# A change to a kernel

A Trainium2 kernel in raw Bass. Each change is traced through the code before it is run; then its result is given, and at the end why.

## The inputs

From the reference program:

~~~python
D_MODEL = 1024
BATCH = 1
SEQ = 512
DEPTH = 1
N_BRANCH = 4
MIX_WIDTH = D_MODEL // N_BRANCH
EPS = 1e-6
Q_BLOCK = 128
A_HEAD_DIM = 64
A_HEADS = MIX_WIDTH // A_HEAD_DIM
IDX_HEADS = 8
IDX_DIM = 32
TOPK_MAX = 256
POOL_WINDOWS = (2, 4, 8, 16)
POOL_GROUPS = len(POOL_WINDOWS)
POOL_GROUP_DIM = MIX_WIDTH // POOL_GROUPS
GMLP_CHUNK = 128
GMLP_GROUPS = 4
GMLP_GROUP_DIM = MIX_WIDTH // GMLP_GROUPS
SB_HEAD_DIM = 64
SB_HEADS = MIX_WIDTH // SB_HEAD_DIM
D_FF = ((8 * D_MODEL + 3 * 256 - 1) // (3 * 256)) * 256
SPLIT_SIZES = (
    MIX_WIDTH, MIX_WIDTH, MIX_WIDTH,
    IDX_HEADS * IDX_DIM,
    IDX_DIM,
    IDX_HEADS,
    MIX_WIDTH,
    MIX_WIDTH, MIX_WIDTH,
    MIX_WIDTH, MIX_WIDTH, MIX_WIDTH,
    N_BRANCH * D_MODEL,
)
D_IN = sum(SPLIT_SIZES)
kernel_name = "hybrid_gated_dsa_pool_gmlp_stickbreak"
_drawn_inputs = setup_inputs
def setup_inputs(seed: int = 0) -> dict:
    key = jax.random.key(seed)
    ks = jax.random.split(key, 17)
    f32 = jnp.float32
    def nrm(k, shape, s):
        return jax.random.normal(k, shape, f32) * s
    return {
        "x": nrm(ks[0], (BATCH, SEQ, D_MODEL), 1.0),
        "mix_norm": 1.0 + nrm(ks[1], (DEPTH, D_MODEL), 0.05),
        "w_in": nrm(ks[2], (DEPTH, D_MODEL, D_IN), D_MODEL ** -0.5),
        "attn_q_norm": 1.0 + nrm(ks[3], (DEPTH, A_HEAD_DIM), 0.05),
        "attn_k_norm": 1.0 + nrm(ks[4], (DEPTH, A_HEAD_DIM), 0.05),
        "pool_w": nrm(ks[5], (DEPTH, POOL_GROUPS, POOL_GROUP_DIM, POOL_GROUP_DIM), POOL_GROUP_DIM ** -0.5),
        "pool_scale": 1.0 + nrm(ks[6], (DEPTH, MIX_WIDTH), 0.05),
        "gmlp_norm": 1.0 + nrm(ks[7], (DEPTH, MIX_WIDTH), 0.05),
        "gmlp_w_s": nrm(ks[8], (DEPTH, GMLP_GROUPS, GMLP_CHUNK, GMLP_CHUNK), GMLP_CHUNK ** -0.5),
        "gmlp_b": 1.0 + nrm(ks[9], (DEPTH, GMLP_GROUPS, GMLP_CHUNK), 0.1),
        "w_branch": nrm(ks[10], (DEPTH, N_BRANCH, MIX_WIDTH, D_MODEL), MIX_WIDTH ** -0.5),
        "w_out": nrm(ks[11], (DEPTH, D_MODEL, D_MODEL), D_MODEL ** -0.5),
        "ffn_norm": 1.0 + nrm(ks[12], (DEPTH, D_MODEL), 0.05),
        "w_ffn_gate": nrm(ks[13], (DEPTH, D_MODEL, D_FF), D_MODEL ** -0.5),
        "w_ffn_up": nrm(ks[14], (DEPTH, D_MODEL, D_FF), D_MODEL ** -0.5),
        "w_ffn_down": nrm(ks[15], (DEPTH, D_FF, D_MODEL), D_FF ** -0.5),
    }
def setup_inputs(seed=0):
    import zlib
    import numpy as np
    out = dict(_drawn_inputs(seed))
    spreads = {}
    factors = {'attn_q_norm': 8.0,
     'attn_k_norm': 8.0,
     'gmlp_norm': 5.109,
     'pool_scale': 3.996,
     'gmlp_b': 2.821,
     'ffn_norm': 3.755}
    for name, (base, spread) in spreads.items():
        noise = np.random.default_rng([zlib.crc32(name.encode()), seed]).standard_normal(out[name].shape)
        drawn = base * np.exp(spread * noise) if base else spread * noise
        out[name] = __import__('jax').numpy.asarray(drawn.astype(out[name].dtype))
    for name, factor in factors.items():
        out[name] = (out[name] * factor).astype(out[name].dtype)
    return out
~~~

## The kernel

This version passes the check below. Parts that the changes do not touch are left out, as marked.

~~~python
from contextlib import ExitStack
import concourse.bass as bass
from concourse import mybir
ALU = mybir.AluOpType
ACT = mybir.ActivationFunctionType
AX = mybir.AxisListType
F32 = mybir.dt.float32
F32R = mybir.dt.float32r
BF16 = mybir.dt.bfloat16
P = 128
EPS = 1e-6
TOPK = 128
POOL_WINDOWS = (2, 4, 8, 16)
PAD = POOL_WINDOWS[-1]
HEADS = 4
HEAD_DIM = 64
# ... lines 17 to 22 left out
def hybrid_layer(nc, x, mix_norm, w_in, attn_q_norm, attn_k_norm, pool_w, pool_scale, gmlp_norm,
                 gmlp_w_s, gmlp_b, w_branch, w_out, ffn_norm, w_ffn_gate, w_ffn_up, w_ffn_down, out):
    _, SEQ, D = x.shape
    N_BRANCH, MIX = w_branch.shape[1:3]
    D_FF = w_ffn_gate.shape[2]
    TT = SEQ // P
    KT = D // P
    MT = MIX // P
    CW = 256
    CT = CW // P
    CHUNK = KT * CW
    HALF = D // 2
    KC = CHUNK // HALF
    SCALE = float(HEAD_DIM) ** -0.5
    assert SEQ == 512 and D == 1024 and MIX == 256 and TT * P == SEQ
    widths = [MIX, MIX, MIX, IDX_HEADS * IDX_DIM, IDX_DIM, IDX_HEADS, MIX, MIX, MIX, MIX, MIX, MIX]
    names = ["aq", "ak", "av", "iq", "ik", "iw", "pin", "gu", "gv", "sq", "sk", "sv"]
# ... lines 40 to 44 left out
    chunks.append(("rows", in_cols(w_in, col["ik"], P), KT, P, "ik"))
    chunks.append(("rows", in_cols(w_in, col["iq"]), KT, CW, "iq"))
    for n in ("aq", "ak", "av", "gv"):
        chunks.append(("toks", in_cols(w_in, col[n]), KT, CW, n))
    for n in ("gu", "pin", "sq", "sk"):
        chunks.append(("rows", in_cols(w_in, col[n]), KT, CW, n))
# ... lines 51 to 53 left out
    for m, n in enumerate(BRANCHES):
        for q in range(D // CW):
            chunks.append(("rows", in_cols(w_in, col["gl"] + n * D + q * CW), KT, CW, ("gate", m, q)))
        chunks.append(("proj", w_branch[0, n].rearrange("(k p) d -> p k d", p=P), MT, D, m))
    def acc_chunks(w, k0, nk, group):
        for half in range(2):
            for k in range(0, nk, KC):
                kn = min(KC, nk - k)
                src = w[0, (k0 + k) * P:(k0 + k + kn) * P, half * HALF:(half + 1) * HALF]
                chunks.append(("acc", src.rearrange("(k p) d -> p k d", p=P), kn, HALF,
# ... lines 64 to 67 left out
    PAIRS = [(D_FF // CW + 1) // 2, D_FF // CW // 2]
# ... lines 69 to 79 left out
    for kind, _, _, cols, _ in chunks:
        fill_at.append(f)
        f += {"rows": cols // P, "toks": 2, "proj": KT, "acc": 0, "ffn": CT}[kind]
    fill_at.append(f)
    with ExitStack() as ctx:
        top = [(nc.sbuf_base + 63) // 64 * 64]
        def place(name, shape, dt=F32, at=None):
            size = 4
            for n in shape[1:]:
                size *= n
            if at is None:
                at = top[0]
                top[0] += (size + 63) // 64 * 64
            return nc.alloc_sbuf_tensor_at(name, shape, dt, offset=at)
        def sem(name):
            return ctx.enter_context(nc.semaphore(name))
        KB = 1024
        VECS = KT + 2 * MT + 2
        NORMS = 2 * TT * HEADS + TT
        X0 = top[0]
        x_sb = place("x_sb", [P, TT, D])
        gv = place("gv", [P, TT, MIX], at=X0)
        gu = place("gu", [P, MT, SEQ], at=X0 + 4 * KB)
        mixed = place("mixed", [P, MT, SEQ], at=X0 + 8 * KB)
        sv = place("sv", [P, TT, MIX], at=X0 + 12 * KB)
        h_hi = place("h_hi", [P, KT, SEQ], F32R)
        h_lo = place("h_lo", [P, KT, SEQ], F32R)
# ... lines 107 to 109 left out
        L0 = top[0]
        gates = place("gates", [P, KT, SEQ])
        merged = place("merged", [P, KT, SEQ])
        o_hi = place("o_hi", [P, 3, MT, SEQ], F32R)
        o_lo = place("o_lo", [P, 3, MT, SEQ], F32R)
        act_junk = place("act_junk", [P, 2, D], at=L0)
        dve_junk = place("dve_junk", [P, 2, D], at=L0 + 20 * KB)
        qk = place("qk", [P, 2, TT, MIX], at=L0)
        iq_hi = place("iq_hi", [P, 2, SEQ], F32R, at=L0 + 32 * KB)
        iq_lo = place("iq_lo", [P, 2, SEQ], F32R, at=L0 + 36 * KB)
        sq_tmp = place("sq_tmp", [P, TT, MIX], at=L0 + 8 * KB)
        PW = PAD + SEQ
        pin = place("pin", [P, MT, PW], at=L0 + 12 * KB)
        s2 = place("s2", [P, MT, PW], at=L0 + 12 * KB + 8 * PW)
        s4 = place("s4", [P, MT, PW], at=L0 + 12 * KB + 16 * PW)
        s8 = place("s8", [P, 1, PW], at=L0 + 12 * KB + 24 * PW)
        s16 = place("s16", [P, 1, PW], at=L0 + 12 * KB + 28 * PW)
        h2 = place("h2", [P, TT, D], at=L0)
# ... lines 128 to 139 stand in the diff
        score = place("score", [P, 9 * P])
        S0 = top[0]
        iq_stack = place("iq_stack", [P, IDX_HEADS, SEQ], F32R, at=X0)
        ik_stack = place("ik_stack", [P, SEQ], F32R)
        ikw = place("ikw", [P, SEQ])
        top[0] = S0 + 8 * KB
        relu = place("relu", [P, 4, SEQ])
        stick_buf = place("stick", [P, 1280], at=S0)
        stick_lo = place("stick_lo", [P, 1280], F32R, at=S0)
        beta = place("beta", [P, 1280], at=S0 + 5 * KB)
        stick_hi = place("stick_hi", [P, 1280], F32R, at=S0 + 10 * KB)
        prob = place("prob", [P, HEADS, SEQ], at=S0)
        probT = place("probT", [P, HEADS, SEQ], at=S0 + 8 * KB)
# ... lines 153 to 159 left out
        causal = place("causal", [P, SEQ])
        vrow = place("vrow", [VECS, P])
        vcol = place("vcol", [P, VECS])
        ws = place("ws", [P, 4, P], at=S0 + 12 * KB)
        wsT = place("wsT", [P, 4, P])
        gb = place("gb", [P, MT, P])
        pw = place("pw", [P, MT, HEAD_DIM])
        iw = place("iw", [P, TT, IDX_HEADS])
        ramp = place("ramp", [P, MT, PAD])
        window = place("window", [P, MT])
        inv_window = place("inv_window", [P, MT])
# ... lines 171 to 178 left out
        top_logit = place("top_logit", [P, HEADS])
        neg_top = place("neg_top", [P, HEADS])
        total = place("total", [P, HEADS])
        inv_total = place("inv_total", [P, HEADS])
        assert top[0] <= nc.sbuf_usable_end, (top[0], nc.sbuf_usable_end)
        MIXN, PSC, GMN, QN, KN = 0, KT, KT + MT, KT + 2 * MT, KT + 2 * MT + 1
        bank = [ctx.enter_context(nc.psum_tensor(f"bank{i}", [P, 512], F32)) for i in range(8)]
        def acc_bank(a):
            return bank[2 + a % 6]
        names = """raw0 raw1 hi_ready lo_ready acc_chunks filled taken0 taken1
            x0 x1s x2 x3 vec_in ws_in gb_in pw_in gain_in x_back const_made corr_made tril_made
# ... lines 190 to 196 stand in the diff
            tail_filled beta_ready sb_out
            bias_ready logits_filled biased_ready prob_summed prob_ready prob_turned
            probT_ready attn_out proj_added mg_hi_ready mg_lo_ready
            acc_filled x1_taken h2_scaled h2_turned h2_hi_ready h2_lo_ready
            a_hi_ready a_lo_ready stored""".split()
        S = {n: sem(n) for n in names}
        taken = [S["taken0"], S["taken1"]]
        raw_ready = [S["raw0"], S["raw1"]]
        x_ready = [S["x0"], S["x1s"], S["x2"], S["x3"]]
        hi_ready, lo_ready, filled = S["hi_ready"], S["lo_ready"], S["filled"]
        block = ctx.enter_context(nc.Block())
        O_DONE = (2, 4, 8, 10)
# ... lines 209 to 212 left out
        def wait_taken(eng, f):
            eng.wait_ge(taken[f % 2], f // 2 + 1)
# ... lines 215 to 217 left out
        def wait_used(eng, c):
            kind, _, _, _, what = chunks[c]
            if kind != "acc":
                eng.wait_ge(filled, fill_at[c + 1])
            elif what[3]:
                eng.wait_ge(S["acc_filled"], TT * (what[0] + 1))
# ... lines 224 to 226 left out
        def _(sp):
            for t in range(TT):
                sp.dma_start(x_sb[:, t, :], x[0, t * P:(t + 1) * P, :]).then_inc(x_ready[t], 16)
            def load(c):
                _, src, nk, cols, _ = chunks[c]
                if c >= 2:
                    sp.wait_ge(lo_ready, c - 1)
                dst = raw[:, c % 2, 0:nk * cols].rearrange("p (k c) -> p k c", c=cols)
                sp.dma_start(dst, src).then_inc(raw_ready[c % 2], 16)
            load(0)
            sp.dma_start(vrow[0:KT, :], mix_norm[0].rearrange("(k p) -> k p", p=P)).then_inc(S["vec_in"], 16)
            sp.dma_start(vrow[PSC:PSC + MT, :], pool_scale[0].rearrange("(k p) -> k p", p=P)).then_inc(S["vec_in"], 16)
            sp.dma_start(vrow[GMN:GMN + MT, :], gmlp_norm[0].rearrange("(k p) -> k p", p=P)).then_inc(S["vec_in"], 16)
# ... lines 240 to 242 left out
            for c in range(1, MIXER_CHUNKS):
# ... lines 244 to 251 left out
                if c == 26:
                    sp.wait_ge(S["o_lo_ready"], O_DONE[2])
# ... lines 254 to 257 left out
            for part, pairs in enumerate(PAIRS):
                at = part_at[part]
                with sp.Fori(0, pairs) as i:
                    for s, w in enumerate((w_ffn_gate, w_ffn_up)):
                        sp.wait_ge(lo_ready, 2 * i + (at + s - 1))
                        src = w[0][:, bass.ds((i + part * PAIRS[0]) * CW, CW)].rearrange("(k p) c -> p k c", p=P)
                        dst = raw[:, (at + s) % 2, :].rearrange("p (k c) -> p k c", c=CW)
                        sp.dma_start(dst, src).then_inc(raw_ready[(at + s) % 2], 16)
                for c in range(down_at[part], part_at[1] if part == 0 else NC):
                    load(c)
            for tile in range(2 * TT):
                half, t = tile // TT, tile % TT
                sp.wait_ge(S["x1_taken"], 4 * TT + tile + 1)
                sp.dma_start(out[0, t * P:(t + 1) * P, half * HALF:(half + 1) * HALF],
                             x_sb[:, t, half * HALF:(half + 1) * HALF]).then_inc(S["stored"], 16)
            sp.wait_ge(S["stored"], 16 * 2 * TT)
        @block.gpsimd
        def _(pool):
            steps = [0]
            def link(ins):
# ... lines 278 to 283 stand in the diff
            link(pool.memset(identb[:, :], 0.0))
            pool.affine_select(out=identb[:, :], in_=identb[:, :], compare_op=ALU.not_equal, fill=1.0, base=0,
                               pattern=[[-1, P]], channel_multiplier=1).then_inc(S["const_made"], 1)
            link(pool.memset(later[:, :], 0.0))
            pool.affine_select(out=later[:, :], in_=later[:, :], compare_op=ALU.is_gt, fill=MASKED, base=0,
                               pattern=[[1, P]], channel_multiplier=-1).then_inc(S["const_made"], 1)
            pool.memset(neg_one[:, :], -1.0).then_inc(S["const_made"], 1)
            link(pool.memset(neg_tri[:, :], -1.0))
            pool.affine_select(out=neg_tri[:, :], in_=neg_tri[:, :], compare_op=ALU.is_ge, fill=0.0, base=0,
                               pattern=[[-1, P]], channel_multiplier=1).then_inc(S["const_made"], 1)
            link(pool.memset(causal[:, :], 0.0))
            diag = causal[:, SEQ - P:SEQ]
            pool.affine_select(out=diag, in_=diag, compare_op=ALU.is_ge, fill=OUTSIDE, base=0,
                               pattern=[[-1, P]], channel_multiplier=1).then_inc(S["const_made"], 1)
            pool.dma_start(ws[:, :, :], gmlp_w_s[0].rearrange("g t s -> t g s")).then_inc(S["ws_in"], 16)
            for g in range(4):
# ... lines 300 to 305 stand in the diff
            link(pool.iota(ramp[:, :, :], pattern=[[0, MT], [1, PAD]], base=1, channel_multiplier=0,
                      allow_small_or_imprecise_dtypes=True))
            for g, w in enumerate(POOL_WINDOWS):
                rows = slice((g % 2) * 64, (g % 2) * 64 + 64)
                link(pool.memset(window[rows, g // 2:g // 2 + 1], float(w)))
                link(pool.memset(inv_window[rows, g // 2:g // 2 + 1], 1.0 / w))
            for i in range(MT):
                last = pool.tensor_scalar(ramp[:, i, :], ramp[:, i, :], window[:, i:i + 1], None, ALU.min)
            last.then_inc(S["corr_made"], 1)
            link(pool.memset(pin[:, :, 0:PAD], 0.0))
            wait_chunk_taken(pool, 7)
            link(pool.tensor_tensor(s2[:, :, 1:PW], pin[:, :, 1:PW], pin[:, :, 0:PW - 1], ALU.add))
            link(pool.tensor_tensor(s4[:, :, 3:PW], s2[:, :, 3:PW], s2[:, :, 1:PW - 2], ALU.add))
# ... lines 319 to 324 stand in the diff
                    wait_taken(pool, fill_at[PROJ_AT[m]] + d)
                    if m > 1:
                        pool.wait_ge(S["proj_added"], y + 1 - KT)
                    pool.tensor_tensor(merged[:, d, :], merged[:, d, :], two[:, y % 2, :], ALU.add)\
                        .then_inc(S["proj_added"], 1)
        @block.scalar
        def _(act):
            nact = nc.scalar
            steps = [0]
            def link(ins):
                steps[0] += 1
                ins.then_inc(S["act_step"], 1)
# ... lines 337 to 353 left out
            take_root(slice(0, TT))
            split(0)
            act.wait_ge(S["rstd_ready"], 1)
            nact.activation(x_sb[:, TT - 1, :], x_sb[:, TT - 1, :], ACT.Copy, scale=rstd[:, TT - 1:TT])\
# ... lines 358 to 360 left out
            for k in range(KT):
                act.wait_ge(S["h_turned"], k + 1)
                nact.activation(h_hi[:, k, :], bank[2 + k % 6][:, :], ACT.Copy, scale=vcol[:, MIXN + k:MIXN + k + 1])\
                    .then_inc(S["h_hi_ready"], 1)
            def stack_high(queries, src, heads, scale):
                for x in range(2):
                    own = slice(64 * x, 64 * x + 64)
                    for rows in (slice(0, 64), slice(64, 128)) if queries else (own,):
                        ins = nact.activation((q_stack if queries else k_stack)[rows, heads(x), :], src[own], ACT.Copy,
                                              scale=scale)
                ins.then_inc(S["q_hi_ready" if queries else "k_hi_ready"], 1)
            def evac(c):
                kind, _, _, _, what = chunks[c]
                for f in range(fill_at[c], fill_at[c + 1]):
# ... lines 375 to 379 left out
                    if what == "ik":
# ... lines 381 to 386 left out
                    if what == "iq":
                        nact.activation(iq_hi[:, j, :], wide, ACT.Copy).then_inc(S["iq_hi_ready"], 1)
                        continue
                    if what in ("aq", "ak"):
                        ins = nact.activation(qk[:, int(what == "ak"), 2 * j:2 * j + 2, :], toks, ACT.Copy)
                    elif what == "av":
                        ins = nact.activation(av[:, 2 * j:2 * j + 2, :], toks, ACT.Copy)
                    elif what == "gv":
                        ins = nact.activation(gv[:, 2 * j:2 * j + 2, :], toks, ACT.Gelu_apprx_tanh)
                    elif what == "gu":
                        ins = nact.activation(gu[:, j, :], wide, ACT.Gelu_apprx_tanh)
                    elif what == "pin":
                        ins = nact.activation(pin[:, j, PAD:PW], wide, ACT.Copy)
                    elif what in ("sq", "sk"):
                        stack_high(what == "sq", b, lambda x: 2 * j + x, SCALE if what == "sq" else 1.0)
                        continue
                    elif what == "sv":
                        ins = nact.activation(sv[:, 2 * j:2 * j + 2, :], toks, ACT.Copy)
                    else:
                        _, m, q = what
# ... lines 407 to 410 left out
                        ins = nact.activation(gates[:, CT * q + j, :], wide, ACT.Sigmoid)
                    ins.then_inc(taken[f % 2], 1)
# ... lines 413 to 420 left out
            def turned_qk(which):
                for pair in range(2):
# ... lines 423 to 425 left out
                    nact.activation((qT, kT)[which][:, pair, :], bank[2 + 2 * which + pair][:, :], ACT.Copy,
                                    scale=vcol[:, v:v + 1]).then_inc(S["qk_evac"], 1)
            def softplus(h):
# ... lines 429 to 436 left out
                link(nact.activation(stick_buf[:, :], stick_buf[:, :], ACT.Exp, scale=-1.0))
# ... lines 438 to 442 left out
            def breaking(h):
                act.wait_ge(S["tail_filled"], h + 1)
                if h >= 1:
                    act.wait_ge(S["sb_out"], h)
# ... lines 447 to 449 left out
            def stick_out(h):
                act.wait_ge(S["sb_out"], h + 1)
                r = slice(64 * (h % 2), 64 * (h % 2) + 64)
# ... lines 453 to 468 left out
            def out_parts(filled_sem, count, branch, b0, scale):
                for i in range(MT):
                    act.wait_ge(filled_sem, count)
                    s = {} if scale is None else {"scale": vcol[:, scale + i:scale + i + 1]}
                    nact.activation(o_hi[:, O_SET[branch], i, :], bank[b0 + i][:, :], ACT.Copy, **s)\
                        .then_inc(S["o_hi_ready"], 1)
            def slot(c):
# ... lines 476 to 484 left out
                if c == 5:
                    take_root(slice(0, NORMS))
                if c == 7:
# ... lines 488 to 490 left out
                    for i in range(MT):
# ... lines 492 to 514 left out
            for c in range(MIXER_CHUNKS):
                if c + 1 < MIXER_CHUNKS and not split_early(c + 1):
                    split(c + 1)
                if chunks[c][0] in ("rows", "toks"):
# ... lines 519 to 521 left out
                if c == D_SLOT + HEADS + 1:
                    act.wait_ge(S["sb_filled"], HEADS)
                    for queries, src in ((True, qT), (False, kT)):
                        stack_high(queries, src, lambda x: slice(x, HEADS, 2), 1.0)
# ... lines 526 to 530 left out
            def h2_high(t):
                for half in range(2):
                    act.wait_ge(S["h2_turned"], 2 * t + half + 1)
                    ks = slice(half * KT // 2, (half + 1) * KT // 2)
# ... lines 535 to 548 left out
            take_root(slice(0, 1))
            square(TT + 1)
            take_root(slice(1, 2))
# ... lines 552 to 556 left out
            take_root(slice(2, TT))
            h2_high(2)
            h2_high(3)
            for part, pairs in enumerate(PAIRS):
                at, f0 = part_at[part], fill_at[part_at[part]]
                wait_used(act, at - 1)
                with act.Fori(0, pairs) as i:
                    for s in range(2):
# ... lines 565 to 568 left out
                        for j in range(CT):
                            f = f0 + CT * s + j
                            if s == 0:
                                act.wait_ge(filled, 2 * CT * i + (f + 1))
                                act.wait_ge(taken[f % 2], CT * i + f // 2)
                                nact.activation(two[:, j, :], bank[f % 2][:, :], ACT.Silu).then_inc(taken[f % 2], 1)
                            else:
                                act.wait_ge(taken[f % 2], CT * i + (f // 2 + 1))
# ... lines 577 to 582 left out
        def _(dve):
            vec = nc.vector
            steps = [0]
            def link(ins):
                steps[0] += 1
                ins.then_inc(S["dve_step"], 1)
# ... lines 589 to 594 left out
            def split_half(c, second):
                n = chunks[c][2] * chunks[c][3] // 2
                part = slice(n * second, n * (second + 1))
                dve.wait_ge(hi_ready, c + 1)
                ins = vec.tensor_tensor(w_lo[:, c % 2, part], raw[:, c % 2, part], w_hi[:, c % 2, part].bitcast(F32),
                                        ALU.subtract)
                ins.then_inc(lo_ready if second else S["dve_step"], 1)
# ... lines 602 to 613 left out
            for t in (1, 3):
                dve.wait_ge(x_ready[t], 16)
                link(vec.tensor_tensor_reduce(out=dve_junk[:, t // 2, :], in0=x_sb[:, t, :], in1=x_sb[:, t, :],
                                              scale=1.0, scalar=0.0, op0=ALU.mult, op1=ALU.add,
# ... lines 618 to 620 left out
            inverse_root(slice(0, TT))
# ... lines 622 to 624 left out
            split(0)
            for k in range(KT):
                dve.wait_ge(S["h_hi_ready"], k + 1)
                vec.scalar_tensor_tensor(out=h_lo[:, k, :], in0=bank[2 + k % 6][:, :],
                                         scalar=vcol[:, MIXN + k:MIXN + k + 1], in1=h_hi[:, k, :].bitcast(F32),
                                         op0=ALU.mult, op1=ALU.subtract).then_inc(S["h_lo_ready"], 1)
            def constants():
                dve.wait_ge(S["const_made"], 5)
                vec.tensor_copy(one_r[:, :], neg_one[:, :])
                vec.tensor_copy(tri_r[:, :], neg_tri[:, :]).then_inc(S["signs_ready"], 1)
                dve.wait_ge(S["corr_made"], 1)
# ... lines 636 to 646 stand in the diff
                        ins = vec.tensor_tensor(k_stack[other, heads(x), :], src[own],
                                                k_stack[own, heads(x), :].bitcast(F32), ALU.subtract)
                return ins
            def indexer(b):
                w = P * (b + 1)
                acc = score[:, score_at[b]:score_at[b] + w]
                for h in range(IDX_HEADS):
                    n = IDX_HEADS * (b - 1) + h
                    dve.wait_ge(S["relu_ready"], n + 1)
                    if h > 0:
                        dve.wait_ge(S["relu_used"], n)
                    vec.scalar_tensor_tensor(out=acc, in0=relu[:, n % 4, 0:w], scalar=iw[:, b, h:h + 1],
                                             in1=causal[:, SEQ - w:SEQ] if h == 0 else acc,
# ... lines 660 to 682 left out
            def norm_scale():
                inverse_root(slice(0, NORMS))
                link(vec.tensor_scalar(rstd[:, 0:16], rstd[:, 0:16], SCALE, None, ALU.mult))
# ... lines 686 to 692 left out
            def gate_mixed():
# ... lines 694 to 696 left out
                for i in range(MT):
# ... lines 698 to 703 left out
                for i in range(MT):
                    dve.wait_ge(S["o_hi_ready"], i + 1)
                    vec.tensor_tensor(o_lo[:, O_SET[0], i, :], mixed[:, i, :], o_hi[:, O_SET[0], i, :].bitcast(F32),
                                      ALU.subtract).then_inc(S["o_lo_ready"], 1)
            def pool_means():
                dve.wait_ge(S["windows_summed"], 1)
                tiles = ((s2, 0, 0), (s4, 0, 1), (s8, 0, 0), (s16, 0, 1))
                for g, (s, i, up) in enumerate(tiles):
                    r = slice(64 * up, 64 * up + 64)
                    link(vec.tensor_tensor(s[r, i, PAD:2 * PAD], s[r, i, PAD:2 * PAD], ramp[r, g // 2, :], ALU.mult))
                for g, (s, i, up) in enumerate(tiles):
                    r = slice(64 * up, 64 * up + 64)
# ... lines 716 to 719 left out
            def out_parts(branch, b0, scale):
                for i in range(MT):
                    dve.wait_ge(S["o_hi_ready"], O_DONE[branch] - MT + i + 1)
                    hi = o_hi[:, O_SET[branch], i, :].bitcast(F32)
                    lo = o_lo[:, O_SET[branch], i, :]
                    if scale is None:
                        ins = vec.tensor_tensor(lo, bank[b0 + i][:, :], hi, ALU.subtract)
                    else:
                        ins = vec.scalar_tensor_tensor(out=lo, in0=bank[b0 + i][:, :],
                                                       scalar=vcol[:, scale + i:scale + i + 1], in1=hi,
                                                       op0=ALU.mult, op1=ALU.subtract)
                    ins.then_inc(S["o_lo_ready"], 1)
# ... lines 732 to 742 left out
            def stick_out(h):
                dve.wait_ge(S["o_hi_ready"], O_DONE[1] + h + 1)
                r = slice(64 * (h % 2), 64 * (h % 2) + 64)
                vec.tensor_tensor(o_lo[r, O_SET[2], h // 2, :], bank[2 + 3 * (h % 2)][r, :],
                                  o_hi[r, O_SET[2], h // 2, :].bitcast(F32), ALU.subtract).then_inc(S["o_lo_ready"], 1)
            def biased(b):
                w = P * (b + 1)
                bias = causal[:, SEQ - P:SEQ] if b == 0 else score[:, score_at[b]:score_at[b] + w]
# ... lines 751 to 753 left out
                else:
                    dve.wait_ge(S["sb_out"], HEADS)
                for h in range(HEADS):
                    dve.wait_ge(S["logits_filled"], HEADS * b + h + 1)
                    vec.tensor_tensor_reduce(out=prob[:, h, 0:w], in0=bank[2 + h][:, 0:w], in1=bias, scale=1.0,
# ... lines 759 to 773 left out
            def slot(c):
                if c == 0:
                    constants()
                if IDX_SLOT <= c < IDX_SLOT + 3:
                    if c == IDX_SLOT:
                        dve.wait_ge(S["iw_ready"], 1)
                        dve.wait_ge(S["const_made"], 6)
# ... lines 781 to 788 left out
                if c == 8:
                    pool_means()
                if c == 9:
                    out_parts(1, 6, PSC)
                if D_SLOT <= c < D_SLOT + HEADS + 2:
                    k = c - D_SLOT
                    if k >= 2:
                        stick_out(k - 2)
                    if k <= HEADS:
                        top_rounds(c)
                    if k < HEADS:
                        stick(k)
# ... lines 801 to 807 stand in the diff
                    b, odd = (c - A_SLOT) // 2, (c - A_SLOT) % 2
                    if not odd and b < TT:
                        biased(b)
                        normalised(b)
                    elif not odd:
                        out_parts(3, 6, None)
            def merged_low(d):
                dve.wait_ge(S["mg_hi_ready"], d + 1)
                vec.tensor_tensor(h_lo[:, d, :], merged[:, d, :], h_hi[:, d, :].bitcast(F32), ALU.subtract)\
                    .then_inc(S["mg_lo_ready"], 1)
            for c in range(MIXER_CHUNKS):
                kind, _, _, _, what = chunks[c]
                if c + 1 < MIXER_CHUNKS and kind != "proj" and not split_early(c + 1):
                    split(c + 1)
                if what == "ik":
                    dve.wait_ge(S["ik_hi_ready"], 1)
                    vec.tensor_tensor(ik_stack[64:96, :], bank[0][0:32, :], ik_stack[0:32, :].bitcast(F32),
                                      ALU.subtract).then_inc(taken[0], 1)
                if what == "iq":
                    for j in range(MT):
                        dve.wait_ge(S["iq_hi_ready"], j + 1)
                        b = (fill_at[c] + j) % 2
                        vec.tensor_tensor(iq_lo[:, j, :], bank[b][:, :], iq_hi[:, j, :].bitcast(F32),
                                          ALU.subtract).then_inc(taken[b], 1)
                if what == "sq":
                    dve.wait_ge(S["o_lo_ready"], O_DONE[0])
                if what in ("sq", "sk"):
# ... lines 835 to 841 stand in the diff
                    split(c + 2)
                if kind == "proj":
                    for d in range(KT):
                        if d in (2, 5):
                            split_half(c + 1, d == 5)
                        f = fill_at[c] + d
                        dve.wait_ge(filled, f + 1)
                        if d == 0:
                            wait_chunk_taken(dve, c - 1)
                        y = (what - 1) * KT + d
                        if what > 0 and y >= 2:
                            dve.wait_ge(S["proj_added"], y - 1)
                        dst = merged[:, d, :] if what == 0 else two[:, y % 2, :]
                        vec.tensor_tensor(dst, bank[f % 2][:, :], gates[:, d, :], ALU.mult)\
                            .then_inc(taken[f % 2], 1)
                        if what == N_BRANCH - 1 and d >= KT // 2:
                            merged_low(d - KT // 2)
                    if what == N_BRANCH - 1:
                        for d in range(KT // 2, KT):
                            merged_low(d)
                if kind == "acc" and what[0] == 0 and what[3]:
                    for t in range(TT):
                        a = what[0] * TT + t
# ... lines 865 to 867 left out
                        v = x_sb[:, t, (what[0] % 2) * HALF:(what[0] % 2 + 1) * HALF]
                        vec.tensor_tensor(v, v, acc_bank(a)[:, :], ALU.add).then_inc(S["x1_taken"], 1)
                slot(c)
            def h2_low(t):
                for half in range(2):
                    dve.wait_ge(S["h2_hi_ready"], 2 * t + half + 1)
                    ks = slice(half * KT // 2, (half + 1) * KT // 2)
# ... lines 875 to 885 left out
            def norm(t0, t1):
# ... lines 887 to 889 left out
                inverse_root(slice(t0, t1))
# ... lines 891 to 906 left out
            for part, pairs in enumerate(PAIRS):
                at, f0 = part_at[part], fill_at[part_at[part]]
                hid = CT * part * PAIRS[0]
                with dve.Fori(0, pairs) as i:
                    for s in range(2):
# ... lines 912 to 917 left out
                        for j in range(CT):
                            f = f0 + CT * s + j
                            dve.wait_ge(filled, 2 * CT * i + (f + 1))
                            dve.wait_ge(taken[f % 2], CT * i + f // 2)
                            vec.tensor_tensor(a32[:, j, :], bank[f % 2][:, :], two[:, j, :], ALU.mult)\
                                .then_inc(taken[f % 2], 1)
# ... lines 924 to 940 left out
        def _(pe):
            mm = nc.tensor.matmul
            def three(dst, l_hi, l_lo, r_hi, r_lo, start, stop):
                mm(dst, l_hi, r_hi, start=start, stop=False)
                mm(dst, l_hi, r_lo, start=False, stop=False)
                return mm(dst, l_lo, r_hi, start=False, stop=stop)
            def take_bank(f):
                if f >= 2:
                    pe.wait_ge(taken[f % 2], f // 2)
                return bank[f % 2]
            def rows_chunk(slot_, cols, f0, wait_bank):
                for j in range(cols // P):
                    wait_bank(j)
                    b = bank[(f0 + j) % 2]
                    for k in range(KT):
                        w = slice(k * cols + j * P, k * cols + (j + 1) * P)
# ... lines 957 to 959 left out
            def toks_chunk(slot_, f0, wait_bank, between):
                for j in range(2):
                    wait_bank(j)
                    for t in range(2):
                        if j or t:
                            between(2 * j + t)
                        rows = slice((2 * j + t) * P, (2 * j + t + 1) * P)
                        for k in range(KT):
                            w = slice(k * CW, (k + 1) * CW)
                            last = three(bank[(f0 + j) % 2][:, t * CW:(t + 1) * CW], h_hi[:, k, rows], h_lo[:, k, rows],
                                         w_hi[:, slot_, w], w_lo[:, slot_, w], k == 0, k == KT - 1)
                    last.then_inc(filled, 1)
            def proj_chunk(slot_, c, m):
                pe.wait_ge(S["o_lo_ready"], O_DONE[m])
                for d in range(KT):
                    b = take_bank(fill_at[c] + d)
                    for k in range(MT):
                        w = slice(k * D + d * P, k * D + (d + 1) * P)
                        last = three(b[:, :], w_hi[:, slot_, w], w_lo[:, slot_, w], o_hi[:, O_SET[m], k, :],
                                     o_lo[:, O_SET[m], k, :], k == 0, k == MT - 1)
                    last.then_inc(filled, 1)
            def acc_chunk(c, l_hi, l_lo):
                _, _, nk, _, (group, k0, first, last_) = chunks[c]
                for k in range(nk):
# ... lines 984 to 987 left out
                    for t in range(TT):
# ... lines 989 to 991 left out
                        rows, w = slice(t * P, (t + 1) * P), slice(k * HALF, (k + 1) * HALF)
                        end = last_ and k == nk - 1
                        ins = three(acc_bank(a)[:, :], l_hi[:, k0 + k, rows], l_lo[:, k0 + k, rows],
                                    w_hi[:, c % 2, w], w_lo[:, c % 2, w], first and k == 0, end)
                        if end:
                            ins.then_inc(S["acc_filled"], 1)
                if not last_:
                    ins.then_inc(S["acc_chunks"], 1)
            pe.wait_ge(S["const_made"], 1)
# ... lines 1001 to 1017 left out
            for k in range(KT):
# ... lines 1019 to 1021 left out
                w = slice(k * P, (k + 1) * P)
# ... lines 1023 to 1025 left out
            def indexer(b, heads):
                if b == 1 and heads[0] == 0:
                    pe.wait_ge(S["iq_stacked"], 16 * 12)
                w = P * (b + 1)
                for h in heads:
# ... lines 1031 to 1033 left out
                    mm(bank[2 + n % 4][:, 0:w], iq_stack[0:96, h, b * P:(b + 1) * P], ik_stack[0:96, 0:w],
# ... lines 1035 to 1043 left out
            def mix_chunks():
                pe.wait_ge(S["v_normed"], TT)
                for g in range(4):
                    for n in range(TT):
                        last = mm(bank[6 + g // 2][64 * (g % 2):64 * (g % 2) + 64, n * P:(n + 1) * P],
                                  gv[:, n, g * 64:(g + 1) * 64], wsT[:, g, :], start=True, stop=True)
                last.then_inc(S["mix_filled"], 1)
            def pool_map():
                pe.wait_ge(S["pooled_ready"], 1)
                pe.wait_ge(S["pw_in"], 64)
                pe.wait_ge(S["mixed_ready"], 1)
                for g, (s, i) in enumerate(((s2, 0), (s4, 0), (s8, 0), (s16, 0))):
                    r = slice(64 * (g % 2), 64 * (g % 2) + 64)
                    last = mm(bank[6 + g // 2][r, :], pw[r, g // 2, :], s[r, i, PAD:PW], start=True, stop=True)
                last.then_inc(S["pool_filled"], 1)
# ... lines 1059 to 1065 stand in the diff
                    b, a = SB_AT[j]
                    w = SEQ - j * P
# ... lines 1068 to 1074 stand in the diff
            def sb_tails(h):
                pe.wait_ge(S["stick_lo_ready"], 3 * (h + 1))
                for i in (0, 1, 3, 2):
                    b, a = SB_AT[i]
                    for j in range(i, TT):
                        w = SEQ - j * P
                        o = a + (j - i) * P
                        for part in (stick_hi, stick_lo):
                            last = mm(bank[2 + 3 * (h % 2) + b][:, o:o + w], (tri_r if i == j else one_r)[:, :],
                                      part[:, SB_COL[j]:SB_COL[j] + w], start=False, stop=True, skip_group_check=True)
                last.then_inc(S["tail_filled"], 1)
            def sb_values(h):
                pe.wait_ge(S["beta_ready"], 3 * (h + 1))
                r = slice(64 * (h % 2), 64 * (h % 2) + 64)
                for j in range(TT):
                    w = SEQ - j * P
                    last = mm(bank[2 + 3 * (h % 2)][r, j * P:SEQ], sv[:, j, h * 64:(h + 1) * 64],
                              beta[:, SB_COL[j]:SB_COL[j] + w], start=(j == 0), stop=(j == TT - 1), skip_group_check=True)
                last.then_inc(S["sb_out"], 1)
            def attn_logits(b):
                if b == 0:
                    pe.wait_ge(S["o_lo_ready"], O_DONE[2])
                else:
# ... lines 1098 to 1107 stand in the diff
                    pe.wait_ge(S["prob_ready"], HEADS * b + h + 1)
                    for j in range(b + 1):
                        last = nc.tensor.transpose(bank[2 + h][:, j * P:(j + 1) * P], prob[:, h, j * P:(j + 1) * P],
                                                   ident[:, :])
                    last.then_inc(S["prob_turned"], 1)
            def attn_values(b):
                for h in range(HEADS):
                    pe.wait_ge(S["probT_ready"], HEADS * b + h + 1)
                    r = slice(64 * (h % 2), 64 * (h % 2) + 64)
                    for j in range(b + 1):
                        last = mm(bank[6 + h // 2][r, b * P:(b + 1) * P], av[:, j, h * 64:(h + 1) * 64],
                                  probT[:, h, j * P:(j + 1) * P], start=(j == 0), stop=(j == b))
                last.then_inc(S["attn_out"], 1)
            def slot(c):
# ... lines 1122 to 1135 left out
                if c == 5:
                    pe.wait_ge(S["iw_ready"], 1)
                    pe.wait_ge(S["ws_ready"], 1)
                if c == 7:
                    mix_chunks()
                    turn_qk(0)
                    turn_qk(1)
                if c == 9:
                    pool_map()
                if D_SLOT <= c < D_SLOT + HEADS + 2:
                    k = c - D_SLOT
# ... lines 1147 to 1152 stand in the diff
                        pe.wait_ge(S["signs_ready"], 1)
                    if k == 2:
                        wait_chunk_taken(pe, 10)
                    if k >= 2:
                        sb_values(k - 2)
                    if 1 <= k <= HEADS:
                        sb_tails(k - 1)
                    if k < HEADS:
                        sb_logits(k)
                if A_SLOT <= c <= A_SLOT + 2 * TT:
                    b, odd = (c - A_SLOT) // 2, (c - A_SLOT) % 2
# ... lines 1164 to 1169 stand in the diff
                        if b > 0:
                            attn_values(b - 1)
                        if b < TT:
                            attn_logits(b)
            def between(c, step):
                if IDX_SLOT <= c - 1 < IDX_SLOT + 3 and step <= 2:
                    indexer(c - IDX_SLOT, range(2 + 2 * step, 4 + 2 * step))
            for c in range(1, MIXER_CHUNKS - 2):
                kind, _, _, cols, what = chunks[c]
                pe.wait_ge(hi_ready, c + 1)
                pe.wait_ge(lo_ready, c + 1)
                if kind == "rows":
# ... lines 1182 to 1184 left out
                elif kind == "proj":
                    proj_chunk(c % 2, c, what)
# ... lines 1187 to 1199 left out
            for pair in range(0, TT, 2):
                for c in range(MIXER_CHUNKS - 2, MIXER_CHUNKS):
# ... lines 1202 to 1204 left out
                    for t in (pair, pair + 1):
                        rows = slice(t * P, (t + 1) * P)
                        if k0 == 0 and pair:
                            pe.wait_ge(S["x1_taken"], TT + t - 5)
                        for k in range(KC):
                            w = slice(k * HALF, (k + 1) * HALF)
                            last = three(acc_bank(TT + t)[:, :], h_hi[:, k0 + k, rows], h_lo[:, k0 + k, rows],
# ... lines 1212 to 1223 left out
            for half in range(2):
                cols = slice(half * SEQ // 2, (half + 1) * SEQ // 2)
                pe.wait_ge(S["h2_lo_ready"], TT * (half + 1))
                for j in range(CT):
                    b = take_bank(f0 + j)
                    for k in range(KT):
                        w = slice(k * CW + j * P, k * CW + (j + 1) * P)
# ... lines 1231 to 1241 left out
            for part, pairs in enumerate(PAIRS):
                at, f0 = part_at[part], fill_at[part_at[part]]
                with pe.Fori(1 - part, pairs) as i:
                    for s in range(2):
# ... lines 1246 to 1248 left out
                        rows_chunk((at + s) % 2, CW, f,
                                   lambda j: pe.wait_ge(taken[(f + j) % 2], CT * i + (f + j) // 2))
# ... lines 1251 to 1272 left out
~~~

## The check

Each version is built for the chip and then run in the instruction-level simulator with its race detector on. The run must end, and the outputs must be finite and agree with the reference within bounds. A version can fail by a data race, a semaphore race, a deadlock, NaN or inf, wrong values, a read of memory that it has not written, or a refusal by the build. The simulator fills memory that was never written with NaN and refuses most reads of bytes that still belong to an earlier tile.

## Change 1, to the kernel above

~~~diff
--- before.py
+++ after.py
@@ -128,12 +128,15 @@
         ffn_gain = place("ffn_gain", [P, D], at=L0 + 16 * KB)
         a_hi = place("a_hi", [P, FF_PART, SEQ], F32R, at=L0)
         a_lo = place("a_lo", [P, FF_PART, SEQ], F32R, at=L0 + FF_PART * SEQ * 4)
+        TWO = top[0]
         two = place("two", [P, 2, SEQ])
         qT = place("qT", [P, MT, SEQ])
         kT = place("kT", [P, MT, SEQ])
         av = place("av", [P, TT, MIX])
         q_stack = place("q_stack", [P, HEADS, SEQ], F32R, at=X0)
-        q_lo = place("q_lo", [P, MT, SEQ], F32R, at=X0 + 8 * KB)
+        stick_q_lo = (place("stick_q_lo", [P, 2, SEQ], F32R, at=X0 + 8 * KB),
+                      place("stick_q_lo2", [P, 2, SEQ], F32R, at=TWO))
+        attn_q_lo = place("attn_q_lo", [P, HEADS, SEQ], F32R, at=X0 + 8 * KB)
         k_stack = place("k_stack", [P, HEADS, SEQ], F32R)
         a32 = place("a32", [P, CT, SEQ], at=top[0] - 8 * KB)
         score_at = [0, 0, 2 * P, 5 * P]
@@ -190,7 +193,7 @@
             squares_summed var_ready root_ready dve_step pool_step act_step
             rstd_ready h_scaled h_last_scaled h_turned h_hi_ready h_lo_ready vec_turned ws_ready ws_turned
             iw_turned iw_ready ik_hi_ready iq_hi_ready iq_stacked idx_filled relu_ready relu_used
-            signs_ready q_hi_ready k_hi_ready stacks_ready
+            signs_ready q_hi_ready k_hi_ready stacks_ready rows_zeroed
             qk_scaled qk_turned qk_evac
             v_normed mix_filled mixed_ready windows_summed pooled_ready pool_filled
             o_hi_ready o_lo_ready sb_filled softplus_ready stick_ready stick_hi_ready stick_lo_ready
@@ -278,6 +281,11 @@
                 steps[0] += 1
                 ins.then_inc(S["pool_step"], 1)
                 pool.wait_ge(S["pool_step"], steps[0])
+            def zero_rows(done, rows_of):
+                for x in range(2):
+                    pool.memset(rows_of(slice(64 - 64 * x, 128 - 64 * x), x).bitcast(F32), 0.0)\
+                        .then_inc(S["rows_zeroed"], 1)
+                    pool.wait_ge(S["rows_zeroed"], done + x + 1)
             link(pool.memset(ident[:, :], 0.0))
             pool.affine_select(out=ident[:, :], in_=ident[:, :], compare_op=ALU.not_equal, fill=1.0, base=0,
                                pattern=[[-1, P]], channel_multiplier=1).then_inc(S["const_made"], 1)
@@ -300,6 +308,8 @@
                 pool.dma_start(gb[(g % 2) * 64:(g % 2) * 64 + 64, g // 2, :],
                                gmlp_b[0, g:g + 1, :].broadcast_to([64, P])).then_inc(S["gb_in"], 16)
                 pool.dma_start(pw[(g % 2) * 64:(g % 2) * 64 + 64, g // 2, :], pool_w[0, g]).then_inc(S["pw_in"], 16)
+            pool.wait_ge(S["const_made"], 6)
+            zero_rows(0, lambda rows, x: stick_q_lo[1][rows, x, :])
             pool.wait_ge(S["ws_in"], 16)
             pool.affine_select(out=ws[:, :, :], in_=ws[:, :, :], compare_op=ALU.is_ge, fill=0.0, base=0,
                                pattern=[[0, 4], [-1, P]], channel_multiplier=1).then_inc(S["tril_made"], 1)
@@ -319,6 +329,11 @@
             link(pool.tensor_tensor(s8[:, 0, 7:PW], s4[:, 1, 7:PW], s4[:, 1, 3:PW - 4], ALU.add))
             pool.tensor_tensor(s16[:, 0, 15:PW], s8[:, 0, 15:PW], s8[:, 0, 7:PW - 8], ALU.add)\
                 .then_inc(S["windows_summed"], 1)
+            pool.wait_ge(S["o_lo_ready"], O_DONE[0])
+            pool.wait_ge(S["windows_summed"], 1)
+            zero_rows(2, lambda rows, x: stick_q_lo[0][rows, x, :])
+            pool.wait_ge(S["sb_out"], HEADS)
+            zero_rows(4, lambda rows, x: attn_q_lo[rows, 2 + x, :])
             for m in range(1, N_BRANCH):
                 for d in range(KT):
                     y = (m - 1) * KT + d
@@ -636,11 +651,11 @@
                 link(vec.reciprocal(ramp[:, :, :], ramp[:, :, :]))
                 for i in range(MT):
                     link(vec.tensor_scalar(ramp[:, i, :], ramp[:, i, :], window[:, i:i + 1], None, ALU.mult))
-            def stack_low(queries, src, heads, tiles, scale):
+            def stack_low(queries, src, heads, low, scale):
                 for x in range(2):
                     own, other = slice(64 * x, 64 * x + 64), slice(64 - 64 * x, 128 - 64 * x)
                     if queries:
-                        ins = vec.scalar_tensor_tensor(out=q_lo[own, tiles, :], in0=src[own], scalar=scale,
+                        ins = vec.scalar_tensor_tensor(out=low(own, x), in0=src[own], scalar=scale,
                                                        in1=q_stack[own, heads(x), :].bitcast(F32),
                                                        op0=ALU.mult, op1=ALU.subtract)
                     else:
@@ -801,7 +816,7 @@
                         stick_low(k)
                     if k == HEADS + 1:
                         dve.wait_ge(S["q_hi_ready"], MT + 1)
-                        stack_low(True, qT, lambda x: slice(x, HEADS, 2), slice(0, MT), 1.0)
+                        stack_low(True, qT, lambda x: slice(x, HEADS, 2), lambda own, x: attn_q_lo[own, x:HEADS:2, :], 1.0)
                         dve.wait_ge(S["k_hi_ready"], MT + 1)
                         stack_low(False, kT, lambda x: slice(x, HEADS, 2), None, 1.0).then_inc(S["stacks_ready"], 1)
                 if A_SLOT <= c <= A_SLOT + 2 * TT:
@@ -835,7 +850,8 @@
                     for j in range(MT):
                         dve.wait_ge(S["q_hi_ready" if what == "sq" else "k_hi_ready"], j + 1)
                         b = (fill_at[c] + j) % 2
-                        stack_low(what == "sq", bank[b], lambda x: 2 * j + x, j, SCALE).then_inc(taken[b], 1)
+                        stack_low(what == "sq", bank[b], lambda x: 2 * j + x,
+                                  lambda own, x: stick_q_lo[j][own, x, :], SCALE).then_inc(taken[b], 1)
                 if not D_SLOT <= c < D_SLOT + HEADS + 1:
                     top_rounds(c)
                 if split_early(c + 2):
@@ -1059,7 +1075,6 @@
             SB_AT = ((0, 0), (1, 0), (2, 0), (1, 384))
             SB_COL = (0, 512, 1024, 896)
             def sb_logits(h):
-                r = slice(64 * (h % 2), 64 * (h % 2) + 64)
                 if h >= 2:
                     pe.wait_ge(S["o_lo_ready"], O_DONE[1] + h - 1)
                 for j in (0, 1, 3, 2):
@@ -1068,7 +1083,7 @@
                     dst = bank[2 + 3 * (h % 2) + b]
                     mm(dst[:, a:a + w], k_stack[:, h, j * P:(j + 1) * P], q_stack[:, h, j * P:SEQ],
                        start=(j != 3), stop=False, skip_group_check=True)
-                    mm(dst[:, a:a + w], k_stack[r, h, j * P:(j + 1) * P], q_lo[r, h // 2, j * P:SEQ],
+                    mm(dst[:, a:a + w], k_stack[:, h, j * P:(j + 1) * P], stick_q_lo[h // 2][:, h % 2, j * P:SEQ],
                        start=False, stop=False, skip_group_check=True)
                     last = mm(dst[:, a:a + P], identb[:, :], later[:, :], start=False, stop=True, skip_group_check=True)
                 last.then_inc(S["sb_filled"], 1)
@@ -1098,10 +1113,9 @@
                     pe.wait_ge(S["probT_ready"], HEADS * b)
                 w = P * (b + 1)
                 for h in range(HEADS):
-                    r = slice(64 * (h % 2), 64 * (h % 2) + 64)
                     mm(bank[2 + h][:, 0:w], q_stack[:, h, b * P:(b + 1) * P], k_stack[:, h, 0:w],
                        start=True, stop=False)
-                    mm(bank[2 + h][:, 0:w], q_lo[r, h // 2, b * P:(b + 1) * P], k_stack[r, h, 0:w],
+                    mm(bank[2 + h][:, 0:w], attn_q_lo[:, h, b * P:(b + 1) * P], k_stack[:, h, 0:w],
                        start=False, stop=True).then_inc(S["logits_filled"], 1)
             def attn_turn(b):
                 for h in range(HEADS):
@@ -1147,6 +1161,7 @@
                     if k == 0:
                         wait_chunk_taken(pe, 8)
                         wait_chunk_taken(pe, 9)
+                        pe.wait_ge(S["rows_zeroed"], 4)
                         pe.wait_ge(S["qk_evac"], 4)
                         pe.wait_ge(S["o_lo_ready"], O_DONE[1])
                         pe.wait_ge(S["relu_ready"], 3 * IDX_HEADS)
@@ -1164,6 +1179,7 @@
                     if c == A_SLOT:
                         wait_chunk_taken(pe, 4)
                         pe.wait_ge(S["stacks_ready"], 1)
+                        pe.wait_ge(S["rows_zeroed"], 6)
                     if odd:
                         attn_turn(b)
                     else:
~~~

### Trace

1. Hunks in order.
 - Layout: `TWO = top[0]` is taken just before `two`. `q_lo` is replaced by `stick_q_lo` (a pair of [P,2,512] F32R tensors, at X0+8 KB and at TWO) and by `attn_q_lo` ([P,4,512], at X0+8 KB).
 - Semaphores: `rows_zeroed` is added.
 - Pool: helper `zero_rows`; a call (0) on `stick_q_lo[1]` early; a call (2) on `stick_q_lo[0]` after `windows_summed`; a call (4) on `attn_q_lo[rows, 2 + x]` after `sb_out`.
 - DVE: `stack_low` takes a `low` callable, with two call sites changed.
 - PE: `sb_logits` and `attn_logits` contract over 128 rows instead of 64; waits `rows_zeroed` 4 at k == 0 and 6 at A_SLOT.

2. Bytes. `x_sb` covers X0..X0+16 KB: `gv` 0-4, `gu` 4-8, `mixed` 8-12, `sv` 12-16, `q_stack` 0-8, `iq_stack` 0-16. `stick_q_lo[0]` takes 8-12, the bytes of `mixed` and the old `q_lo`. `attn_q_lo` takes 8-16, so its heads 2 and 3 lie on `sv`. `stick_q_lo2` lies exactly on the 4 KB of `two`. All use `at=`, so no space is added.

3. Arithmetic. `stack_high` for queries writes q_hi into both halves of a head. `k_stack` has k_hi in `own` and k_lo in `other`. The first matmul gives (k_hi + k_lo)·q_hi. The old second one gave k_hi·q_lo over 64 rows. The new one adds k_lo·0 over the other 64. Both `k_stack` halves are written (ACT, DVE), and the values are finite. The result is equal if the zero rows are right.

4. Zero rows. x=0 gives `slice(64,128)` in slot 0; x=1 gives `slice(0,64)` in slot 1. DVE `own` is 0..64 for x=0 and 64..128 for x=1. For stick heads, h=0: j=0,x=0; h=3: j=1,x=1, read as `stick_q_lo[1][:, 1, ...]`. These are complementary, and each slot is fully written. For attention, `attn_q_lo[own, x:HEADS:2, :]` writes heads 0,2 in rows 0..64 and heads 1,3 in rows 64..128. Heads 2 and 3 get zeros from call (4). Heads 0 and 1 rely on the zeros of call (2): slot stride and base are identical (2 KB per head at X0+8 KB), and between them DVE writes only `own` rows. All 128 rows of all four heads are covered.

5. Counts. `const_made` is raised by ident, identb, later, neg_one, neg_tri, causal: 6, so Pool's wait for 6 is met by its own instructions. `rows_zeroed` goes 1,2 / 3,4 / 5,6, each followed by Pool's wait for that value. PE's 4 can only mean calls (0) and (2) are complete, and 6 all three. One producer, serialised: no ambiguous wait.

6. Is `mixed` dead at call (2)? Pool waits `o_lo_ready` O_DONE[0] = 2. These two increments sit on DVE's subtractions `mixed[:, i, :] - o_hi`, each after `o_hi_ready` i+1, so the ACT copy has also finished. The earlier `iq_stack` bytes were replaced by `mixed` itself, which precedes. DVE's own `stack_low` for `sq` has the same wait and touches disjoint partitions. The o_lo increments depend on `mix_filled`, not on Pool's later work.

7. Is `sv` dead when heads 2 and 3 of `attn_q_lo` are written? Pool waits `sb_out` HEADS = 4, the last matmul of `sb_values(3)`. PE matmuls complete in program order, per the Trainium skill's TensorE page, so all `sv` reads are over. DVE shows no direct `sb_out` wait in front of `stack_low(True, qT, ...)`. In slot k = HEADS+1 = 5, however, `stick_out(3)` comes first; it waits `o_hi_ready` >= 4+3+1 = 8. ACT's `stick_out(3)` waits `sb_out` 4 before its copy. The chain orders DVE after the reads of `sv`, and after `sb_logits(0)` and `(1)` too.

8. `two` as `stick_q_lo[1]`. Writers: Pool zeros early; DVE own rows for `sq` j=1. PE readers are `sb_logits(2)` and `(3)`, behind `wait_chunk_taken(pe, 8)` and `rows_zeroed` 4. With ik=0, iq=1, aq..gv 2-5, gu, pin, sq, sk = 6-9 (8 and 9 fit the waits), sv=10, gates start at 11, projections at 15, 20, 25, 30. `two` is first written for what > 0, so chunk 20, after `dve.wait_ge(filled, f + 1)`, which follows the stick logits on PE provided D_SLOT+3 < 20. D_SLOT is left out. The wait for chunk 10 at k == 2 and pooling's `out_parts` at c == 9 fit D_SLOT about 10, giving logits in slots 10-13. For m = 0 DVE writes `merged`, not `two`.

9. Could Pool's wait for `sb_out` 4 block the additions? DVE in projection 1 needs `proj_added` from y = 2 on, and Pool adds only after call (4). If `sb_values(3)`, slot D_SLOT+5, fell at chunk 20 or later this would be a cycle. Attention needs nine slots, finishing before projection 30, so A_SLOT <= 21, and the stick slots come first. With D_SLOT about 10, `sb_out` 4 comes in slot 15. No cycle at that placing.

10. PE waiting at k == 0 for `rows_zeroed` 4: call (2) needs Pool past `windows_summed` and DVE's first two o_lo increments. PE then already waits O_DONE[1] = 4 there, which DVE reaches only after `windows_summed` via `pool_means`. No new dependency on PE's later slots. At A_SLOT, 6 needs `sb_out` 4, already issued by PE.

11. Return of `x` into X0..X0+16 KB. SP's reload is left out apart from `sp.wait_ge(S["o_lo_ready"], O_DONE[2])` at c == 26. The old `q_stack` and `q_lo` needed that reload to wait for the last logits. If tile 3 (`sv` bytes) were reloaded on a weaker wait, `attn_q_lo` heads 2 and 3 would now be exposed. No printed line shows such a split wait; this remains a residual risk.

12. Operands. `low(own, x)` is [64,512] against `src[own]` [64,512]; for `qT` all are [64,2,512]. The DVE SBUF inputs share a start quadrant. Pool memsets touch SBUF only, at rows 0 or 64. The zeros are written as F32 and read as F32R; zero is exact in either. Whether the build objects to an F32 writer of an F32R matmul operand the Trainium skill does not say. `one_r` being copied from `neg_one` keeps that doubt alive.

13. Leftover names: `q_lo` is gone from all changed call sites, and `r` was removed only where unused. The PSUM start flags are unchanged, and output regions are identical.

14. Weighing: the riskiest access is DVE writing `attn_q_lo` heads 2 and 3 over `sv`. `stick_out(3)`'s wait for `o_hi_ready` 8 closes it. Remaining doubts are the unseen reload of `x` and a builder check on F32R zeros. The forecast is a pass.

Verdict before the run: it passes the check (chance of passing: 77 in 100).

### Result

The version read memory that it had not written, or went out of bounds.

~~~text
RuntimeError: Attempt to read data for sbuf tensor attn_q_lo_85 (id: 42) accessed memory that's potentially conflicting with
  - stick_q_lo_83 (line 93, 
~~~

## Trying a fix

The message says that a read through `attn_q_lo_85` meets bytes still held by `stick_q_lo_83`; it is cut after "line 93,", so any further tile it names is unseen. `stick_q_lo[0]` and heads 0 and 1 of `attn_q_lo` share X0+8 KB to X0+12 KB. Step 4 lets those heads reuse the zeros of call (2), but that call writes them as `stick_q_lo[0]`. Later DVE writes only `own` rows through `attn_q_lo`, and call (4), `attn_q_lo[rows, 2 + x, :]`, covers heads 2 and 3 only. So `attn_logits` reads 64 rows of heads 0 and 1 that the older tensor still owns. The repair can write the complementary rows of all four heads through `attn_q_lo`. Call (4) is the place: it already follows the last stick read and precedes PE's wait for 6. `stick_q_lo[1]` has no such handover: `two` is rewritten whole.

~~~diff
--- before.py
+++ after.py
@@ -334,5 +334,5 @@
             zero_rows(2, lambda rows, x: stick_q_lo[0][rows, x, :])
             pool.wait_ge(S["sb_out"], HEADS)
-            zero_rows(4, lambda rows, x: attn_q_lo[rows, 2 + x, :])
+            zero_rows(4, lambda rows, x: attn_q_lo[rows, x:HEADS:2, :])
             for m in range(1, N_BRANCH):
                 for d in range(KT):
~~~

For x=0 the memset takes rows 64 to 128 of heads 0 and 2, for x=1 rows 0 to 64 of heads 1 and 3: exactly what DVE leaves. Counts 5 and 6 stay. `sb_out` 4 follows the PE reads of `stick_q_lo[0]`, so the added writes are ordered, and they miss DVE's partitions. The left-out reload of `x` over heads 2 and 3 remains the main risk, since the failed read may have hidden a fault there; a pass is still likelier. Chance of passing: 83 in 100.

The patched version passed the check.

The run confirms that heads 0 and 1, as read through `attn_q_lo`, need a write under `attn_q_lo`, and that the left-out reload of `x`, the forecast's risk, passes the check. The added memset rows put zeros over bytes that already hold zeros, so the patch quiets the ownership check and stores the same data; the patched version was not run on a chip. It keeps the whole change, at the price of clearing the zero rows of heads 0 and 1 twice.

## Why change 1 failed

The deciding rule is the stated check, which "refuses most reads of bytes that still belong to an earlier tile". Before the change one tensor, `q_lo`, served both the stick and the attention matmuls. DVE wrote through `q_lo[own, tiles, :]` every row that `q_lo[r, h // 2, ...]` read, so no zeros had to pass from one name to another.

By the code only the checker objects. The zeros are waited for through `rows_zeroed`, and DVE's writes leave those rows alone. No chip run shows this (not run).

The trace in hindsight. Step 4 went wrong. It says "Heads 0 and 1 rely on the zeros of call (2): slot stride and base are identical", and closes on equal addresses and values. It assumed that bytes written through one tensor may be read through another placed over them. The check's own sentence on bytes of an earlier tile forbids that, and a list of the writers under the name `attn_q_lo`, set against the matmul's `[:, h, ...]`, would have shown it.

Step 14 then ranked the write over `sv` as the riskiest access. That write is ordered by `stick_out(3)`, as step 7 found. The doubts in steps 11 and 12, the reload of `x` and F32 zeros in an F32R operand, also apply to the patched version, which keeps the `.bitcast(F32)` memsets and passed.

To carry over. When overlaid tensors share bytes, list the writers under the name being read for every partition and byte that the read takes. Equal addresses and correct values do not satisfy a checker that tracks which tensor owns the bytes.
